# A change to a kernel

A Trainium2 kernel in Tile. Each change is traced through the code before it is run; then its result is given, and at the end why.

## The inputs

From the reference program:

~~~python
D_MODEL = 2048
BATCH = 1
SEQ = 256
DEPTH = 1
GRID_W = 64
CTX_LEN = 256
N_HEADS_ATTN = 16
HEAD_DIM = 64
D_ATTN = N_HEADS_ATTN * HEAD_DIM
D_MIX = D_MODEL
D_CONV = D_MIX - D_ATTN
N_CONV_GROUPS = 16
CONV_WIDTH = 3
WIN_H = 8
WIN_W = 16
ROW_BLOCK = 2
D_FF = 5632
ROPE_BASE = 10000.0
EPS = 1e-6
N_MOD = 9
SPLITS = (D_ATTN, 2 * D_ATTN, 3 * D_ATTN, 3 * D_ATTN + D_CONV, 3 * D_ATTN + 2 * D_CONV)
D_IN = 3 * D_ATTN + 3 * D_CONV
kernel_name = "hybrid_na_shortconv_macaron_dit_layer"
_drawn_inputs = setup_inputs
def setup_inputs(seed: int = 0) -> dict:
    key = jax.random.key(seed)
    ks = jax.random.split(key, 24)
    f32 = jnp.float32
    L, D = DEPTH, D_MODEL
    def nrm(k, shape, s):
        return jax.random.normal(k, shape, f32) * s
    def gain(k, shape):
        return 1.0 + 0.05 * jax.random.normal(k, shape, f32)
    return {
        "x": nrm(ks[0], (BATCH, SEQ, D), 1.0),
        "c": nrm(ks[1], (BATCH, D), 1.0),
        "ctx": nrm(ks[2], (BATCH, CTX_LEN, D), 1.0),
        "c_ctx": nrm(ks[3], (D,), 1.0),
        "w_ada": nrm(ks[4], (L, D, N_MOD * D), 0.5 * D ** -0.5),
        "b_ada": nrm(ks[5], (L, N_MOD * D), 0.02),
        "ff1_norm": gain(ks[6], (L, D)),
        "ff1_w_in": nrm(ks[7], (L, D, 2 * D_FF), D ** -0.5),
        "ff1_w_out": nrm(ks[8], (L, D_FF, D), D_FF ** -0.5),
        "mix_norm": gain(ks[9], (L, D)),
        "w_in": nrm(ks[10], (L, D, D_IN), D ** -0.5),
        "q_norm": gain(ks[11], (L, HEAD_DIM)),
        "k_norm": gain(ks[12], (L, HEAD_DIM)),
        "rpb": nrm(ks[13], (L, N_HEADS_ATTN, 2 * WIN_H - 1, 2 * WIN_W - 1), 0.1),
        "conv_w": nrm(ks[14], (L, CONV_WIDTH, D_CONV), CONV_WIDTH ** -0.5),
        "conv_b": nrm(ks[15], (L, D_CONV), 0.02),
        "out_norm_attn": gain(ks[16], (L, D_ATTN)),
        "out_norm_conv": gain(ks[17], (L, D_CONV)),
        "w_out": nrm(ks[18], (L, D_MIX, D), D_MIX ** -0.5),
        "ff2_norm": gain(ks[19], (L, D)),
        "ff2_w_in": nrm(ks[20], (L, D, 2 * D_FF), D ** -0.5),
        "ff2_w_out": nrm(ks[21], (L, D_FF, D), D_FF ** -0.5),
    }
def setup_inputs(seed=0):
    import zlib
    import numpy as np
    out = dict(_drawn_inputs(seed))
    spreads = {}
    factors = {'ff1_norm': 7.116,
     'mix_norm': 2.911,
     'q_norm': 8.0,
     'k_norm': 8.0,
     'rpb': 40.716,
     'conv_b': 64.0,
     'out_norm_attn': 25.79,
     'out_norm_conv': 25.75,
     'ff2_norm': 8.0}
    for name, (base, spread) in spreads.items():
        noise = np.random.default_rng([zlib.crc32(name.encode()), seed]).standard_normal(out[name].shape)
        drawn = base * np.exp(spread * noise) if base else spread * noise
        out[name] = __import__('jax').numpy.asarray(drawn.astype(out[name].dtype))
    for name, factor in factors.items():
        out[name] = (out[name] * factor).astype(out[name].dtype)
    return out
~~~

## The kernel

This version passes the check below.

~~~python
from collections import deque
from contextlib import ExitStack
import numpy as np
import concourse.bacc as bacc
import concourse.bass as bass
import concourse.tile as tile
from concourse import mybir
from concourse.bass_utils import run_bass_kernel_spmd
F32 = mybir.dt.float32
F32R = mybir.dt.float32r
BF16 = mybir.dt.bfloat16
AF = mybir.ActivationFunctionType
ALU = mybir.AluOpType
P = 128
D = 2048
KT = D // P
S = 256
L = 256
T = S + L
DFF = 5632
NF = DFF // P
CH = 4
NCH = NF // CH
H = 16
HD = 64
DA = 1024
GW = 64
WIN_H, WIN_W = 8, 16
EPS = 1e-6
RB = 2 * WIN_W - 1
BIG = 1.0e30
LEAD = 8
NU = 2
N_PE = 4
N1, N2 = 1, 3
QKV = (0, 2, 4, 3, 1, 5)
D1, D2, D3 = 5.0, 3.0, 5.0
C_FF1, C_MIX, C_FF2, C_ON, C_CW, C_CB, C_BADA = 0, 16, 32, 48, 64, 88, 96
N_PRM = 96 + 9 * KT
class Weights:
    def __init__(self, nc, pool, ahead_dma=3, ahead_split=2):
        self.nc, self.pool = nc, pool
        self.ad, self.asp = ahead_dma, ahead_split
        self.todo = deque()
        self.loaded = deque()
        self.ready = deque()
    def plan(self, aps, whole=False):
        self.todo.extend((ap, whole) for ap in aps)
    def _load(self):
        ap, whole = self.todo.popleft()
        n = ap.shape[-1]
        raw = self.pool.tile([P, 1024], F32, tag="wraw", bufs=4, name="wraw")
        self.nc.sync.dma_start(out=raw[:, :n], in_=ap)
        self.loaded.append((raw, n, whole))
    def _split(self):
        raw, n, whole = self.loaded.popleft()
        if whole:
            self.ready.append((None, None, raw))
            return
        hi = self.pool.tile([P, 1024], F32R, tag="whi", bufs=3, name="whi")
        lo = self.pool.tile([P, 1024], F32R, tag="wlo", bufs=3, name="wlo")
        self.nc.scalar.copy(out=hi[:, :n], in_=raw[:, :n])
        self.nc.vector.tensor_sub(lo[:, :n], raw[:, :n], hi[:, :n].bitcast(F32))
        self.ready.append((hi, lo, raw))
    def next(self):
        while self.todo and len(self.loaded) + len(self.ready) < self.ad + 1:
            self._load()
        while self.loaded and len(self.ready) < self.asp + 1:
            self._split()
            if self.todo:
                self._load()
        return self.ready.popleft()
def build(nc, tc, ctx, I, out):
    dve, act, pe, pool = nc.vector, nc.scalar, nc.tensor, nc.gpsimd
    ctx.enter_context(tc.manual_schedule(engines={mybir.EngineType.PE}))
    cp = ctx.enter_context(tc.tile_pool(name="const", bufs=1))
    xp = ctx.enter_context(tc.tile_pool(name="state", bufs=1))
    wp = ctx.enter_context(tc.tile_pool(name="weights", bufs=4))
    npl = ctx.enter_context(tc.tile_pool(name="norm", bufs=1))
    ps = ctx.enter_context(tc.tile_pool(name="psum", bufs=8, space=bass.MemoryType.PSUM))
    def bank(name):
        return ps.tile([P, 512], F32, tag="bank", bufs=8, name=name)
    def work(name, n=T):
        return npl.tile([P, T], F32, tag="work", bufs=4, name=name)[:, :n]
    clock = [0.0]
    side = []
    def go(gen, after=0.0):
        side.append([clock[0] + after, gen])
    def tick(us):
        clock[0] += us
        for e in list(side):
            if e[0] <= clock[0]:
                d = next(e[1], None)
                if d is None:
                    side.remove(e)
                else:
                    e[0] = clock[0] + d
    def flush():
        while side:
            e = min(side, key=lambda e: e[0])
            d = next(e[1], None)
            if d is None:
                side.remove(e)
            else:
                e[0] += d
    cT = cp.tile([P, KT, 2], F32, name="cT")
    nc.sync.dma_start(out=cT, in_=I["cT"])
    xg = [xp.tile([P, 4, T], F32, tag=f"x{g}", name=f"x{g}") for g in range(4)]
    X = [xg[k // 4][:, k % 4, :] for k in range(KT)]
    for g in range(4):
        nc.sync.dma_start(out=xg[g], in_=I["x"][:, 4 * g : 4 * g + 4, :])
    prm = cp.tile([P, N_PRM], F32, name="prm")
    nc.sync.dma_start(out=prm, in_=I["prm"])
    ident = cp.tile([P, P], F32, name="ident")
    nc.sync.dma_start(out=ident, in_=I["ident"])
    sel = cp.tile([P, 2], F32, name="sel")
    nc.sync.dma_start(out=sel, in_=I["sel"])
    ones = cp.tile([P, P], F32, name="ones")
    dve.memset(ones, 1.0)
    nhalf = cp.tile([P, 32], F32, name="nhalf")
    dve.memset(nhalf, -0.5)
    sc = cp.tile([P, 2 * KT + 30], F32, name="sc")
    dve.memset(sc[:, 2 * KT :], 0.0)
    act.activation(sc[:, : 2 * KT], cT.rearrange("p k v -> p (k v)"), AF.Silu)
    def cvec(kk):
        return sc[:, 2 * kk : 2 * kk + 32]
    def pcol(c):
        return prm[:, c : c + 1]
    def bada(s, dt):
        return pcol(C_BADA + s * KT + dt)
    mods = cp.tile([P, 9, KT, 2], F32, name="mods")
    pool.memset(mods, 0.0)
    gsc = cp.tile([P, 3, KT, 2], F32, name="gsc")
    hgate = cp.tile([P, 2, KT, 2], F32, name="hgate")
    half = cp.tile([P, 2], F32, name="half")
    b1 = cp.tile([P, KT], F32, name="b1")
    dve.tensor_scalar(out=b1, in0=prm[:, C_BADA + KT : C_BADA + 2 * KT], scalar1=1.0, scalar2=None, op0=ALU.add)
    W = Weights(nc, wp)
    def split_tiles(k):
        hh = xp.tile([P, T], F32R, tag=f"hhi{k}", name=f"hhi{k}")
        hl = xp.tile([P, T], F32R, tag=f"hlo{k}", name=f"hlo{k}")
        return hh, hl
    def mm3(o, w, x, first, last):
        (wh, wl), (xh, xl) = w, x
        pe.matmul(o, lhsT=wh, rhs=xh, start=first, stop=False, skip_group_check=True)
        pe.matmul(o, lhsT=wh, rhs=xl, start=False, stop=False, skip_group_check=True)
        pe.matmul(o, lhsT=wl, rhs=xh, start=False, stop=last, skip_group_check=True)
    def rsqrt_cols(src, n, inv):
        v, w, y, t, r = (npl.tile([P, 32], F32, tag=f"rs_{c}", bufs=2 if c == "r" else 1, name=f"rs_{c}")[:, :n] for c in "vwytr")
        dve.tensor_scalar(out=v, in0=src, scalar1=inv, scalar2=EPS, op0=ALU.mult, op1=ALU.add)
        pool.tensor_tensor(out=y, in0=v, in1=nhalf[:, :n], op=ALU.pow)
        dve.tensor_scalar(out=w, in0=v, scalar1=-0.5, scalar2=None, op0=ALU.mult)
        dve.tensor_mul(t, y, y)
        dve.tensor_mul(t, t, w)
        dve.scalar_tensor_tensor(out=r, in0=t, scalar=1.5, in1=y, op0=ALU.add, op1=ALU.mult)
        return r
    def col_sums(st, c0, sq, nt, first, last):
        for j in range(nt):
            pe.matmul(st[:, c0 + j : c0 + j + 1], lhsT=sq[:, j * P : (j + 1) * P], rhs=ones[:, 0:1],
                      start=(first and j == 0), stop=last, skip_group_check=True)
    class Stat:
        def __init__(self, n, feats, name, acc=None):
            self.n, self.feats, self.name, self.seen = n, feats, name, 0
            self.acc = npl.tile([P, T], F32, tag="accsq", bufs=1, name=name + "_acc")[:, :n] if acc is None else acc
        def add(self, src, early=False):
            n = self.n
            self.seen += 1
            if self.seen == 1:
                act.activation(self.acc, src, AF.Square)
                return
            if early:
                self.sq = work(self.name + "_sq", n)
            else:
                self.sq = npl.tile([P, T], F32, tag="sq", bufs=2, name=self.name + "_sq")
            act.activation(self.sq[:, :n], src, AF.Square)
            self.whole = early
            if early or self.seen < self.feats // P:
                dve.tensor_add(self.acc, self.acc, self.sq[:, :n])
        def sums(self):
            nt = self.n // P
            self.st = bank("stat")
            col_sums(self.st, 0, self.acc, nt, True, self.whole)
            if not self.whole:
                col_sums(self.st, 0, self.sq, nt, False, True)
        def spread(self):
            n, nt = self.n, self.n // P
            self.r = r = rsqrt_cols(self.st[:, :nt], nt, 1.0 / self.feats)
            dg = npl.tile([P, T], F32, tag="sq", bufs=2, name="diag")
            for j in range(nt):
                q = dg[:, j * P : (j + 1) * P]
                if j % 2:
                    act.activation(q, ident, AF.Copy, scale=r[:, j : j + 1])
                else:
                    dve.tensor_scalar(out=q, in0=ident, scalar1=r[:, j : j + 1], scalar2=None, op0=ALU.mult)
            self.now = bank("spread")[:, :n]
            pe.matmul(self.now, lhsT=ones, rhs=dg[:, :n], start=True, stop=True)
            self.R = npl.tile([P, T], F32, tag="R", bufs=1, name=self.name + "_R")[:, :n]
            act.copy(out=self.R, in_=self.now)
        def finish(self):
            self.sums()
            self.spread()
        def rows(self):
            o, self.now = self.now if self.now is not None else self.R, None
            return o
    def make_h(k, stat, n, sec_shift, T_):
        hh, hl = split_tiles(k)
        t = work("h_raw", T_)
        R = stat.rows()
        for v in range(T_ // S):
            sl = slice(v * S, (v + 1) * S)
            dve.tensor_mul(t[:, sl], X[k][:, sl], R[:, sl])
            dve.tensor_scalar(out=t[:, sl], in0=t[:, sl], scalar1=gsc[:, n, k, v : v + 1],
                              scalar2=mods[:, sec_shift, k, v : v + 1], op0=ALU.mult, op1=ALU.add)
            act.copy(out=hh[:, sl], in_=t[:, sl])
            dve.tensor_sub(hl[:, sl], t[:, sl], hh[:, sl].bitcast(F32))
        return hh, hl
    def make_u(k, n, uhi, ulo):
        t = work("u_raw", S)
        dve.tensor_scalar(out=t, in0=X[k][:, :S], scalar1=gsc[:, n, k, 0:1], scalar2=None, op0=ALU.mult)
        act.copy(out=uhi[:, k, :], in_=t)
        dve.tensor_sub(ulo[:, k, :], t, uhi[:, k, :].bitcast(F32))
    def shift_products(o, sec, k, w, first, last):
        g = k % 4
        v = mods[:, sec : sec + 2].rearrange("p s k v -> p (s k v)")[:, 2 * k : 2 * k + 32]
        pe.matmul(o[32 * g : 32 * g + 32, :], lhsT=v, rhs=w, start=first, stop=last, tile_position=(0, 32 * g),
                  skip_group_check=True)
    def ada_jobs():
        two = [(s, dt) for s in (2, 3, 4) for dt in range(KT)]
        one = [(s, dt) for s in (5, 6, 7, 8) for dt in range(KT)]
        order = two[N_PE:KT] + [j for i in range(2 * KT) for j in (two[KT + i], one[2 * i], one[2 * i + 1])]
        for s, dt in order:
            for h in range(2):
                yield (s, dt, h)
    jobs = ada_jobs()
    turn = [0]
    def ada_step(ada_t, junk, cb):
        j = next(jobs, None)
        if j is None:
            return False
        s, dt, h = j
        nv = 2 if s < 5 else 1
        a = ada_t[turn[0] % len(ada_t)]
        turn[0] += 1
        nc.sync.dma_start(out=a, in_=I["w_ada_t"][s - 2, dt, :, h * 1024 : (h + 1) * 1024])
        for v in range(nv):
            m, acc = mods[:, s, dt, v : v + 1], half[:, v : v + 1]
            dve.tensor_tensor_reduce(out=junk, in0=a, in1=cb[:, v, h * 1024 : (h + 1) * 1024], scale=1.0,
                                     scalar=acc if h else bada(s, dt), op0=ALU.mult, op1=ALU.add,
                                     accum_out=m if h else acc)
        if h == 1:
            if s in (2, 8):
                dve.tensor_scalar(out=hgate[:, 0 if s == 2 else 1, dt, :nv], in0=mods[:, s, dt, :nv], scalar1=0.5,
                                  scalar2=None, op0=ALU.mult)
            if s in (4, 7):
                n = 1 if s == 4 else 2
                dve.tensor_scalar(out=gsc[:, n, dt, :nv], in0=mods[:, s, dt, :nv], scalar1=1.0,
                                  scalar2=pcol((C_MIX if n == 1 else C_FF2) + dt), op0=ALU.add, op1=ALU.mult)
        return True
    def gate_project(dt):
        pa = bank("ada")
        for j in range(2):
            a = W.next()[2].rearrange("p (k c) -> p k c", c=P)
            for i in range(8):
                g = i % 4
                pe.matmul(pa[32 * g : 32 * g + 32, :P], lhsT=cvec(8 * j + i), rhs=a[:, i, :],
                          start=(j == 0 and i < 4), stop=(j == 1 and i >= 4), tile_position=(0, 32 * g),
                          skip_group_check=True)
        am = work("am", P)
        act.copy(out=am, in_=pa[:, :P])
        yield 2.0
        pm = pa[:, P : P + 2]
        pe.matmul(pm, lhsT=am, rhs=sel, start=True, stop=True)
        dve.tensor_scalar(out=hgate[:, 0, dt, :], in0=pm, scalar1=bada(2, dt), scalar2=0.5, op0=ALU.add, op1=ALU.mult)
    def ff_gate(pl, pa, pb, T_, R=None, sw=None):
        sa, gr = work("sa", T_), work("gr", T_)
        if R is None:
            act.activation(sa, pa[:, :T_], AF.Silu)
            dve.tensor_mul(gr, sa, pb[:, :T_])
        else:
            dve.tensor_mul(sa, pa[:, :T_], R)
            act.activation(sa, sa, AF.Silu, bias=sw[:, 0:1])
            dve.tensor_mul(gr, pb[:, :T_], R)
            dve.scalar_tensor_tensor(out=gr, in0=gr, scalar=sw[:, 2:3], in1=sa, op0=ALU.add, op1=ALU.mult)
        gh = pl.tile([P, T], F32R, tag="ghi", bufs=LEAD, name="ghi")
        gl = pl.tile([P, T], F32R, tag="glo", bufs=LEAD, name="glo")
        act.copy(out=gh[:, :T_], in_=gr)
        dve.tensor_sub(gl[:, :T_], gr, gh[:, :T_].bitcast(F32))
        return gh, gl
    def ff_order(done):
        order = [("in", f) for f in range(done, LEAD)]
        if done == CH:
            for dt in range(N_PE):
                order.insert(2 * dt + 1 if dt < 3 else len(order), ("gate", dt))
        for c in range(NCH):
            order.append(("out", c))
            order += [("in", f) for f in range(LEAD + c * CH, min(LEAD + (c + 1) * CH, NF))]
        return order
    def ff_plan(win, wout, done):
        for what, i in ff_order(done):
            if what == "in":
                W.plan([win(2 * i + ab, hf) for ab in range(2) for hf in range(2)])
            elif what == "gate":
                W.plan([I["w_ada_g"][i, j] for j in range(2)], whole=True)
            else:
                W.plan([wout[dp, i] for dp in range(KT // 2)])
    def ff(pl, hs, T_, n, done, background, finish, G=None):
        G = G if G is not None else {}
        us = 24 * (T_ * 0.4167 + 2) / 1e3
        for what, i in ff_order(done):
            if what == "in":
                banks = []
                for ab in range(2):
                    o = bank("ff_ab")
                    for hf in range(2):
                        wh, wl, _ = W.next()
                        for j in range(8):
                            k = hf * 8 + j
                            cs = slice(j * P, (j + 1) * P)
                            mm3(o[:, :T_], (wh[:, cs], wl[:, cs]), [t[:, :T_] for t in hs[k]], k == 0, k == KT - 1)
                        background()
                        tick(us)
                    banks.append(o)
                G[i] = ff_gate(pl, banks[0], banks[1], T_)
            elif what == "gate":
                gen = gate_project(i)
                go(gen, next(gen))
            else:
                for dp in range(KT // 2):
                    wh, wl, _ = W.next()
                    os_ = [bank("ff_o"), bank("ff_o")]
                    for fs in (range(CH - 1), (CH - 1,)):
                        for d in range(2):
                            for j in fs:
                                cs = slice((d * CH + j) * P, (d * CH + j + 1) * P)
                                mm3(os_[d][:, :T_], (wh[:, cs], wl[:, cs]), [t[:, :T_] for t in G[i * CH + j]],
                                    j == 0, j == CH - 1)
                    background()
                    for d in range(2):
                        k = 2 * dp + d
                        for v in range(T_ // S):
                            sl = slice(v * S, (v + 1) * S)
                            dve.scalar_tensor_tensor(out=X[k][:, sl], in0=os_[d][:, sl],
                                                     scalar=hgate[:, n, k, v : v + 1], in1=X[k][:, sl],
                                                     op0=ALU.mult, op1=ALU.add)
                        if i == NCH - 1:
                            finish(k)
                    tick(us)
                for j in range(CH):
                    del G[i * CH + j]
    W.plan([I["ff1_w0"][k] for k in range(KT)])
    ff_plan(lambda b, hf: I["ff1_w1"][b - 2 * CH, hf], I["ff1_w2"], CH)
    W.plan([I["w_qkv"][g, j] for g in QKV for j in range(8)])
    W.plan([I["w_bcu"][i, hf] for ch in range(8) for i in (8 + ch, 16 + ch, ch) for hf in range(2)])
    W.plan([I["w_out"][d, hf] for dg in (range(8), range(8, 16)) for hf in range(2) for d in dg])
    ff_plan(lambda b, hf: I["ff2_w1"][b, hf], I["ff2_w2"], 0)
    with ExitStack() as e1:
        fp = e1.enter_context(tc.tile_pool(name="ff1", bufs=1))
        cb = fp.tile([P, 2 * D], F32, tag="area0", name="cb")
        area = fp.tile([P, 2 * D], F32, tag="area1", name="area")
        part = area[:, : 3 * T].rearrange("p (b t) -> p b t", t=T)
        ada_t = [area[:, 3 * T + 1024 * i : 3 * T + 1024 * (i + 1)] for i in range(2)]
        junk = area[:, 3 * T + 2048 :].bitcast(BF16)
        hs = []
        with ExitStack() as e0:
            sp = e0.enter_context(tc.tile_pool(name="start", bufs=2))
            def ada_load(dt):
                t = []
                for j in range(4):
                    a = sp.tile([P, 4, 2 * P], F32, tag="a0", bufs=8, name="a0")
                    nc.sync.dma_start(out=a, in_=I["w_ada_n"][dt, :, 4 * j : 4 * j + 4, :])
                    t.append(a)
                return t
            def ada_project(tiles, kk):
                pa = bank("ada")
                for j in range(4):
                    a = tiles[j]
                    for g in range(4):
                        pe.matmul(pa[32 * g : 32 * g + 32, : 2 * P], lhsT=cvec(4 * j + g), rhs=a[:, g, :],
                                  start=(j == 0), stop=(j == 3), tile_position=(0, 32 * g), skip_group_check=True)
                am = ada_t[kk % 2][:, : 2 * P]
                act.copy(out=am, in_=pa[:, : 2 * P])
                return pa, am
            def ada_columns(dt, pa, am):
                pm = pa[:, 2 * P : 2 * P + 4]
                for s in range(2):
                    pe.matmul(pm[:, 2 * s : 2 * s + 2], lhsT=am[:, s * P : (s + 1) * P], rhs=sel, start=True, stop=True)
                dve.tensor_scalar(out=mods[:, 0, dt, :], in0=pm[:, 0:2], scalar1=bada(0, dt), scalar2=None, op0=ALU.add)
                dve.tensor_scalar(out=gsc[:, 0, dt, :], in0=pm[:, 2:4], scalar1=b1[:, dt : dt + 1],
                                  scalar2=pcol(C_FF1 + dt), op0=ALU.add, op1=ALU.mult)
            stat = Stat(T, D, "s1")
            for k in range(KT):
                stat.add(X[k], early=True)
            W.ad = W.asp = 1
            tiles = ada_load(0)
            stat.sums()
            nxt = ada_project(tiles, 0)
            stat.spread()
            ada_columns(0, *nxt)
            hs.append(make_h(0, stat, 0, 0, T))
            acc = [None] * 8
            for k in range(KT):
                tiles = ada_load(k + 1) if k + 1 < KT else None
                wh, wl, _ = W.next()
                for n, b in enumerate((5, 0, 6, 1, 7, 2, 3, 4)):
                    if n == N1 and tiles:
                        nxt = ada_project(tiles, k + 1)
                    if n == N2 and tiles:
                        ada_columns(k + 1, *nxt)
                        hs.append(make_h(k + 1, stat, 0, 0, T))
                    cs = slice(b * P, (b + 1) * P)
                    if b < 5:
                        if k == 0:
                            acc[b] = bank("ff_ab")
                        mm3(acc[b], (wh[:, cs], wl[:, cs]), hs[k], k == 0, k == KT - 1)
                    else:
                        o = bank("ff_p")
                        mm3(o, (wh[:, cs], wl[:, cs]), hs[k], True, True)
                        acc[b] = part[:, b - 5, :]
                        if k == 0:
                            act.copy(out=acc[b], in_=o)
                        else:
                            dve.tensor_add(acc[b], acc[b], o)
            W.ad, W.asp = 3, 2
            nc.sync.dma_start(out=cb, in_=I["crow"].to_broadcast([P, 2 * D]))
            act.activation(cb, cb, AF.Silu)
            cb = cb.rearrange("p (v d) -> p v d", v=2)
        with ExitStack() as e0:
            gp = e0.enter_context(tc.tile_pool(name="ff1g", bufs=1))
            G = {f: ff_gate(gp, acc[2 * f], acc[2 * f + 1], T) for f in range(CH)}
            count = [0]
            def background():
                count[0] += 1
                ada_step(ada_t, junk, cb)
                if count[0] <= 16:
                    ada_step(ada_t, junk, cb)
            stat = Stat(T, D, "s2")
            u = []
            def finish(k):
                if not u:
                    while ada_step(ada_t, junk, cb):
                        pass
                    u.append(fp.tile([P, KT, S], F32R, tag="area0", name="uhi"))
                    u.append(fp.tile([P, KT, S], F32R, tag="area1", name="ulo"))
                stat.add(X[k])
                make_u(k, 1, *u)
            ff(gp, hs, T, 0, CH, background, finish, G)
        qo = [bank("qkv") for _ in range(2)]
        sp_ = bank("shift")
        raws = []
        for j in range(8):
            wh, wl, wr = W.next()
            raws.append(wr)
            for kk in range(2):
                k = 2 * j + kk
                cs = slice(kk * 512, (kk + 1) * 512)
                for tb in range(2):
                    x2 = [t[:, k, tb * P : (tb + 1) * P] for t in u]
                    mm3(qo[tb], x2, (wh[:, cs], wl[:, cs]), k == 0, k == KT - 1)
            if j % 2:
                for i in range(4):
                    k = 2 * j - 2 + i
                    shift_products(sp_, 3, k, raws[j - 1 + i // 2][:, i % 2 * 512 : i % 2 * 512 + 512], k < 4, k >= 12)
            if j == 1:
                stat.sums()
            if j == 3:
                stat.spread()
        am = work("am")
        act.copy(out=am, in_=sp_)
        sw = bank("shiftb")
        pe.matmul(sw, lhsT=sel[:, 0:1].to_broadcast([P, P]), rhs=am, start=True, stop=True)
        swb = npl.tile([P, T], F32, tag="sq", bufs=2, name="swb")
        act.copy(out=swb, in_=sw)
        q0 = [work("qk_raw") for _ in range(2)]
        for tb in range(2):
            dve.scalar_tensor_tensor(out=q0[tb], in0=qo[tb], scalar=stat.r[:, tb : tb + 1], in1=swb,
                                     op0=ALU.mult, op1=ALU.add)
    with ExitStack() as e2:
        mp = e2.enter_context(tc.tile_pool(name="mix", bufs=1))
        hs = [None] * KT
        rope = mp.tile([P, 2, 2, HD], F32, tag="qk_res", bufs=2, name="rope")
        nc.sync.dma_start(out=rope, in_=I["rope"])
        qkn = mp.tile([P, 2, 2, HD], F32, name="qkn")
        nc.sync.dma_start(out=qkn.rearrange("p a b c -> p (a b c)"), in_=I["qkn"].to_broadcast([P, 4 * HD]))
        mask = mp.tile([P, 1, GW], F32, name="mask")
        nc.sync.dma_start(out=mask[:, 0, :], in_=I["mask"])
        tab = mp.tile([P, 2, 2, 2, HD], F32, name="tab")
        qT = mp.tile([P, H // 2, S], F32, name="qT")
        kT = mp.tile([P, H // 2, T], F32, tag="kT", name="kT")
        vt = mp.tile([P, T // P, DA], F32, tag="vt", name="vt")
        aT = [X[k][:, S:] for k in range(8)]
        yT = [X[8 + k][:, S:] for k in range(8)]
        NB = [mp.tile([P, T], F32, tag=f"nb{i}", name=f"nb{i}") for i in range(2)]
        for t in NB:
            pool.memset(t[:, S:], 0.0)
        def head_group(which, g, os_, done=False):
            n = len(os_)
            raws = os_
            if not done:
                raws = [work("qk_raw") for _ in os_]
                for raw, o in zip(raws, os_):
                    act.copy(out=raw, in_=o)
            ss = npl.tile([P, 32], F32, tag="qk_ss", bufs=2, name="qk_ss")
            for tb, raw in enumerate(raws):
                sq = npl.tile([P, T], F32, tag="sq", bufs=2, name="qk_sq")
                act.activation(sq, raw, AF.Square)
                dve.tensor_reduce(out=ss[:, 8 * tb : 8 * tb + 8], in_=sq.rearrange("p (h d) -> p h d", d=HD),
                                  axis=mybir.AxisListType.X, op=ALU.add)
            yield D1
            r = rsqrt_cols(ss[:, : 8 * n], 8 * n, 1.0 / HD)
            yield D2
            for tb, raw in enumerate(raws):
                r3 = raw.rearrange("p (h d) -> p h d", d=HD)
                dve.tensor_mul(r3, r3, r[:, 8 * tb : 8 * tb + 8].unsqueeze(2).to_broadcast([P, 8, HD]))
                res = mp.tile([P, 512], F32, tag="qk_res", bufs=2, name="qk_res")
                res3 = res.rearrange("p (h d) -> p h d", d=HD)
                if tb < 2:
                    t2 = npl.tile([P, T], F32, tag="sq", bufs=2, name="qk_t2")
                    dve.tensor_mul(res3, r3, tab[:, which, tb, 0:1, :].to_broadcast([P, 8, HD]))
                    r5 = raw.rearrange("p (h z s i) -> p h z s i", z=2, s=2, i=16)
                    t5 = t2.rearrange("p (h z s i) -> p h z s i", z=2, s=2, i=16)
                    sn = tab[:, which, tb, 1:2, :].rearrange("p o (z s i) -> p o z s i", z=2, s=2)
                    for s in range(2):
                        dve.tensor_mul(t5[:, :, :, s, :], r5[:, :, :, 1 - s, :],
                                       sn[:, :, :, s, :].to_broadcast([P, 8, 2, 16]))
                    dve.tensor_add(res, res, t2)
                else:
                    dve.tensor_mul(res3, r3, qkn[:, 1, 0:1, :].to_broadcast([P, 8, HD]))
                yield D3
                pt = bank("qk_t")
                for j in range(4):
                    pe.transpose(pt[:, j * P : (j + 1) * P], res[:, j * P : (j + 1) * P], ident)
                dst = qT if which == 0 else kT
                act.copy(out=dst[:, 4 * g : 4 * g + 4, tb * P : (tb + 1) * P],
                         in_=pt.rearrange("p (j t) -> p j t", t=P))
        def qkv_group(g):
            which, gg = g // 2, g % 2
            tbs = 2 if which == 0 else 4
            o = [bank("qkv") for _ in range(tbs)]
            for j in range(8):
                wh, wl, _ = W.next()
                for kk in range(2):
                    k = 2 * j + kk
                    if hs[k] is None:
                        hs[k] = make_h(k, stat, 1, 3, T)
                    cs = slice(kk * 512, (kk + 1) * 512)
                    for tb in range(tbs):
                        xh, xl = (t[:, tb * P : (tb + 1) * P] for t in hs[k])
                        mm3(o[tb], (xh, xl), (wh[:, cs], wl[:, cs]), k == 0, k == KT - 1)
                tick(tbs * 1.3)
            if which == 2:
                for tb in range(tbs):
                    act.copy(out=vt[:, tb, gg * 512 : (gg + 1) * 512], in_=o[tb])
            else:
                gen = head_group(which, gg, o)
                go(gen, next(gen))
        acc2 = npl.tile([P, T], F32, tag="accsq", bufs=1, name="mix_acc")
        stat_a, stat_c = Stat(S, DA, "sa", acc2[:, :S]), Stat(S, DA, "sc", acc2[:, S:])
        def attn_unit(pr, qb):
            nbs = []
            for h in range(2):
                hd = 2 * pr + h
                bs = mp.tile([P, 4, GW], F32, tag="bias", bufs=2, name="bias")
                rpb = I["rpb"]
                for r in range(2):
                    src = bass.AP(tensor=rpb.tensor,
                                  offset=(hd * (2 * WIN_H - 1) + WIN_H - 1 - (2 * qb + r)) * GW * RB + WIN_W - 1,
                                  ap=[[RB - 1, GW], [GW * RB, 4], [1, GW]])
                    nc.sync.dma_start(out=bs[r * GW : (r + 1) * GW], in_=src)
                nbs.append(bs)
            yield 2.0
            for h in range(2):
                pool.tensor_sub(NB[h][:, :S].rearrange("p (r w) -> p r w", w=GW), mask.to_broadcast([P, 4, GW]),
                                nbs[h])
            yield 2.0
            so = [bank("score"), bank("score")]
            for h in range(2):
                pe.matmul(so[h], lhsT=qT[64 * h : 64 * h + 64, pr, qb * P : (qb + 1) * P],
                          rhs=kT[64 * h : 64 * h + 64, pr, :], start=True, stop=True)
            pbs = []
            ms = mp.tile([P, 2], F32, tag="mx", bufs=2, name="mx")
            sm = mp.tile([P, 2], F32, tag="sm", bufs=2, name="sm")
            rs = mp.tile([P, 2], F32, tag="rs", bufs=2, name="rs")
            for h in range(2):
                pb = mp.tile([P, T], F32, tag="prob", bufs=3, name="prob")
                dve.tensor_tensor_reduce(out=pb, in0=so[h], in1=NB[h], scale=1.0, scalar=3.0e38, op0=ALU.add,
                                         op1=ALU.min, accum_out=ms[:, h : h + 1])
                act.activation(pb, pb, AF.Exp, bias=ms[:, h : h + 1], scale=-1.0, accum_out=sm[:, h : h + 1])
                pbs.append(pb)
            yield 2.0
            dve.reciprocal(out=rs, in_=sm)
            for h in range(2):
                dve.tensor_scalar(out=pbs[h], in0=pbs[h], scalar1=rs[:, h : h + 1], scalar2=None, op0=ALU.mult)
            yield 2.0
            PT = []
            for h in range(2):
                pt = bank("pt")
                for j in range(4):
                    pe.transpose(pt[:, j * P : (j + 1) * P], pbs[h][:, j * P : (j + 1) * P], ident)
                t = mp.tile([P, 4, P], F32, tag="pt", bufs=3, name="ptT")
                act.copy(out=t, in_=pt.rearrange("p (j t) -> p j t", t=P))
                PT.append(t)
            yield 2.0
            o = bank("av")
            for j in range(4):
                for h in range(2):
                    hd = 2 * pr + h
                    pe.matmul(o[64 * h : 64 * h + 64, :P], lhsT=vt[:, j, hd * HD : (hd + 1) * HD], rhs=PT[h][:, j, :],
                              start=(j == 0), stop=(j == 3), tile_position=(0, 64 * h), skip_group_check=True)
            a = aT[pr][:, qb * P : (qb + 1) * P]
            act.copy(out=a, in_=o[:, :P])
            if qb == 1:
                stat_a.add(aT[pr])
        def conv_tail(ch, c_, u_, b_):
            us = work("us", S)
            act.copy(out=us, in_=u_[:, :S])
            z = work("z", S + 2)
            pool.memset(z[:, 0:1], 0.0)
            pool.memset(z[:, S + 1 : S + 2], 0.0)
            dve.tensor_mul(z[:, 1 : S + 1], us, c_[:, :S])
            y = yT[ch]
            dve.tensor_scalar(out=y, in0=z[:, 0:S], scalar1=pcol(C_CW + ch), scalar2=pcol(C_CB + ch),
                              op0=ALU.mult, op1=ALU.add)
            for j in (1, 2):
                dve.scalar_tensor_tensor(out=y, in0=z[:, j : j + S], scalar=pcol(C_CW + 8 * j + ch), in1=y,
                                         op0=ALU.mult, op1=ALU.add)
            dve.tensor_mul(y, y, b_[:, :S])
            stat_c.add(y)
        def conv(ch):
            banks = []
            for i in range(3):
                o = bank("bcu")
                for hf in range(2):
                    wh, wl, _ = W.next()
                    for j in range(8):
                        k = hf * 8 + j
                        cs = slice(j * P, (j + 1) * P)
                        mm3(o[:, :S], (wh[:, cs], wl[:, cs]), [t[:, :S] for t in hs[k]], k == 0, k == KT - 1)
                    tick(2.6)
                banks.append(o)
            conv_tail(ch, *banks)
        ys = [None] * KT
        def out_norm(first, stat, src):
            stat.sums()
            yield 1.0
            stat.spread()
            yield 2.0
            for k in range(8):
                hh, hl = split_tiles(first + k)
                dve.scalar_tensor_tensor(out=src[k], in0=src[k], scalar=pcol(C_ON + first + k), in1=stat.rows(),
                                         op0=ALU.mult, op1=ALU.mult)
                act.copy(out=hh[:, :S], in_=src[k])
                dve.tensor_sub(hl[:, :S], src[k], hh[:, :S].bitcast(F32))
                ys[first + k] = (hh, hl)
                if k % 2:
                    yield 0.5
        for w in range(2):
            for tb in range(2):
                for c in range(2):
                    dve.scalar_tensor_tensor(out=tab[:, w, tb, c, :], in0=rope[:, tb, c, :],
                                             scalar=(-(HD ** -0.5) if w == 0 else 1.0), in1=qkn[:, w, c, :],
                                             op0=ALU.mult, op1=ALU.mult)
        gen = head_group(0, 0, q0, True)
        go(gen, next(gen))
        for g in QKV[1:3]:
            qkv_group(g)
        for u in range(8):
            go(attn_unit(u // 2, u % 2), 4.0 + 12.0 * u)
        for g in QKV[3:]:
            qkv_group(g)
        units = []
        for u in range(8, 16):
            units.append(attn_unit(u // 2, u % 2))
            go(units[-1], 8.0 + 10.0 * (u - 8))
        for ch in range(8):
            conv(ch)
            if ch == 6:
                while any(e[1] in units for e in side):
                    tick(1.0)
                go(out_norm(0, stat_a, aT))
        while side:
            tick(1.0)
        assert ys[7] is not None
        go(out_norm(8, stat_c, yT))
        assert len(side) == 1
        stat = Stat(S, D, "s3")
        for dg in (range(8), range(8, 16)):
            ob = [bank("wo") for _ in range(4)]
            for hf in range(2):
                for d in dg:
                    o = ob[d % 4][:, S * (d // 4 % 2) : S * (d // 4 % 2) + S]
                    wh, wl, _ = W.next()
                    for j in range(8):
                        k = hf * 8 + j
                        cs = slice(j * P, (j + 1) * P)
                        mm3(o, (wh[:, cs], wl[:, cs]), [t[:, :S] for t in ys[k]],
                            k == 0 and d // 4 % 2 == 0, k == KT - 1)
                    tick(2.6)
                    if hf == 1:
                        dve.scalar_tensor_tensor(out=X[d][:, :S], in0=o, scalar=mods[:, 5, d, 0:1],
                                                 in1=X[d][:, :S], op0=ALU.mult, op1=ALU.add)
                        stat.add(X[d][:, :S])
                        if d == 0:
                            u = [mp.tile([P, KT, S], F32R, tag=t, name=t) for t in ("vt", "kT")]
                        make_u(d, 2, *u)
        fo = [bank("ff_ab") for _ in range(2 * NU)]
        sp_ = bank("shift")
        for b in range(2 * NU):
            for hf in range(2):
                wh, wl, wr = W.next()
                for j in range(8):
                    k = hf * 8 + j
                    cs = slice(j * P, (j + 1) * P)
                    mm3(fo[b][:, :S], (wh[:, cs], wl[:, cs]), [t[:, k, :] for t in u], k == 0, k == KT - 1)
                for j in range(8):
                    k = hf * 8 + j
                    shift_products(sp_[:, b * P : (b + 1) * P], 6, k, wr[:, j * P : (j + 1) * P], k < 4, k >= 12)
                if (b, hf) == (0, 0):
                    stat.sums()
                if (b, hf) == (1, 0):
                    stat.spread()
                    hs = [make_h(k, stat, 2, 6, S) for k in range(KT)]
        am = work("am")
        act.copy(out=am, in_=sp_)
        sw = bank("shiftt")
        for b in range(2 * NU):
            pe.matmul(sw[:, 2 * b : 2 * b + 2], lhsT=am[:, b * P : (b + 1) * P], rhs=sel, start=True, stop=True)
        swc = cp.tile([P, 4 * NU], F32, name="swc")
        dve.tensor_copy(out=swc, in_=sw[:, : 4 * NU])
    with ExitStack() as e3:
        gp = e3.enter_context(tc.tile_pool(name="ff2", bufs=1))
        G = {f: ff_gate(gp, fo[2 * f], fo[2 * f + 1], S, stat.R, swc[:, 4 * f :]) for f in range(NU)}
        def finish2(k):
            nc.sync.dma_start(out=out[:, k, :], in_=X[k][:, :S])
        ff(gp, hs, S, 1, NU, lambda: None, finish2, G)
def _consts():
    ident = np.eye(P, dtype=np.float32)
    sel = np.zeros((P, 2), np.float32)
    for g in range(4):
        for v in range(2):
            sel[32 * g + v, v] = 1.0
    pos = np.arange(S)
    nf = HD // 4
    inv = (np.float32(10000.0) ** (-np.arange(nf, dtype=np.float32) / np.float32(nf))).astype(np.float32)
    rope = np.zeros((S, 2, HD), np.float32)
    for z, ps in enumerate((pos // GW, pos % GW)):
        ang = ps.astype(np.float32)[:, None] * inv[None, :]
        cos, sin = np.cos(ang).astype(np.float32), np.sin(ang).astype(np.float32)
        o = z * 2 * nf
        rope[:, 0, o : o + nf] = cos
        rope[:, 0, o + nf : o + 2 * nf] = cos
        rope[:, 1, o : o + nf] = -sin
        rope[:, 1, o + nf : o + 2 * nf] = sin
    rope = np.ascontiguousarray(rope.reshape(2, P, 2, HD).transpose(1, 0, 2, 3))
    w = np.arange(GW)
    start = np.clip(w - WIN_W // 2, 0, GW - WIN_W)
    m = np.full((GW, GW), BIG, np.float32)
    for q in range(GW):
        m[q, start[q] : start[q] + WIN_W] = 0.0
    mask = np.ascontiguousarray(np.tile(m, (2, 1)))
    return ident, sel, rope, mask
def _arrays(x, c, ctx, c_ctx, w_ada, b_ada, ff1_norm, ff1_w_in, ff1_w_out, mix_norm, w_in, q_norm, k_norm, rpb,
            conv_w, conv_b, out_norm_attn, out_norm_conv, w_out, ff2_norm, ff2_w_in, ff2_w_out):
    cc = np.ascontiguousarray
    def cols(v):
        return np.asarray(v).reshape(-1, P).T
    def dmaj(v):
        return np.asarray(v)[0].T.reshape(KT, P, -1).transpose(1, 0, 2)
    A = {}
    A["x"] = cc(np.concatenate([dmaj(x), dmaj(ctx)], axis=2))
    c2 = np.stack([np.asarray(c)[0], np.asarray(c_ctx)])
    A["cT"] = cc(c2.reshape(2, KT, P).transpose(2, 1, 0))
    A["crow"] = cc(c2.reshape(1, 2 * D))
    A["prm"] = cc(np.concatenate([cols(v) for v in (ff1_norm, mix_norm, ff2_norm, out_norm_attn, out_norm_conv, conv_w,
                                                    conv_b, b_ada)], axis=1))
    wa = np.asarray(w_ada)[0].reshape(D, 9, KT, P)
    A["w_ada_n"] = cc(wa[:, :2].reshape(KT, P, 2, KT, P).transpose(3, 1, 0, 2, 4).reshape(KT, P, KT, 2 * P))
    A["w_ada_g"] = cc(wa[:, 2, :N_PE].reshape(2, 8, P, N_PE, P).transpose(3, 0, 2, 1, 4).reshape(N_PE, 2, P, 1024))
    A["w_ada_t"] = cc(wa[:, 2:].transpose(1, 2, 3, 0))
    A["ident"], A["sel"], A["rope"], A["mask"] = _consts()
    qn, kn = np.asarray(q_norm)[0], np.asarray(k_norm)[0]
    sw = [(i // 32) * 32 + (i + 16) % 32 for i in range(HD)]
    A["qkn"] = cc(np.stack([qn, qn[sw], kn, kn[sw]]).reshape(1, 4 * HD))
    A["rpb"] = cc(np.broadcast_to(np.asarray(rpb).reshape(-1, 1, RB), (H * (2 * WIN_H - 1), GW, RB)).reshape(-1))
    def ff_in(w):
        v = np.asarray(w)[0].reshape(2, 8, P, 2, NF, P)
        return v.transpose(4, 3, 0, 2, 1, 5).reshape(2 * NF, 2, P, 1024)
    def ff_out(w):
        v = np.asarray(w)[0].reshape(NCH, CH, P, KT // 2, 2, P)
        return cc(v.transpose(3, 0, 2, 4, 1, 5).reshape(KT // 2, NCH, P, 1024))
    w0 = np.asarray(ff1_w_in)[0].reshape(KT, P, 2, NF, P)[:, :, :, :CH]
    A["ff1_w0"] = cc(w0.transpose(0, 1, 3, 2, 4).reshape(KT, P, 2 * CH * P))
    A["ff1_w1"] = cc(ff_in(ff1_w_in)[2 * CH :])
    A["ff1_w2"] = ff_out(ff1_w_out)
    A["ff2_w1"] = cc(ff_in(ff2_w_in))
    A["ff2_w2"] = ff_out(ff2_w_out)
    wi = np.asarray(w_in)[0]
    A["w_qkv"] = cc(wi[:, : 3 * DA].reshape(8, 2, P, 6, 512).transpose(3, 0, 2, 1, 4).reshape(6, 8, P, 1024))
    A["w_bcu"] = cc(wi[:, 3 * DA :].reshape(2, 8, P, 24, P).transpose(3, 0, 2, 1, 4).reshape(24, 2, P, 1024))
    A["w_out"] = cc(np.asarray(w_out)[0].reshape(2, 8, P, KT, P).transpose(3, 0, 2, 1, 4).reshape(KT, 2, P, 1024))
    return A
def kernel(**inputs):
    arrays = _arrays(**{k: np.asarray(v) for k, v in inputs.items()})
    nc = bacc.Bacc("TRN2", target_bir_lowering=False, num_devices=1, dynamic_dma_scratch_size=1024)
    I = {k: nc.dram_tensor(k, a.shape, mybir.dt.from_np(a.dtype), kind="ExternalInput").ap() for k, a in arrays.items()}
    out = nc.dram_tensor("out_0_dram", (P, KT, S), F32, kind="ExternalOutput").ap()
    with tile.TileContext(nc) as tc, ExitStack() as ctx:
        build(nc, tc, ctx, I, out)
    r = run_bass_kernel_spmd(nc, [arrays], core_ids=[0])
    o = np.asarray(r.results[0]["out_0_dram"])
    return np.ascontiguousarray(o.transpose(2, 1, 0).reshape(1, S, D))
~~~

## The check

Each version is built for the chip and then run in the instruction-level simulator with its race detector on. The run must end, and the outputs must be finite and agree with the reference within bounds. A version can fail by a data race, a semaphore race, a deadlock, NaN or inf, wrong values, a read of memory that it has not written, or a refusal by the build. The simulator fills memory that was never written with NaN and refuses most reads of bytes that still belong to an earlier tile. Tile gives a tile its slot at its first write; tiles of one tag take their slots in the order in which the code first writes them, while other ready work may be reordered; a deadlock over slots is found when the kernel is built.

## Change 1, to the kernel above

~~~diff
--- before.py
+++ after.py
@@ -35,6 +35,7 @@
 N1, N2 = 1, 3
 QKV = (0, 2, 4, 3, 1, 5)
 D1, D2, D3 = 5.0, 3.0, 5.0
+HPJ, HPB = 1, 2
 C_FF1, C_MIX, C_FF2, C_ON, C_CW, C_CB, C_BADA = 0, 16, 32, 48, 64, 88, 96
 N_PRM = 96 + 9 * KT
 class Weights:
@@ -202,15 +203,21 @@
         def rows(self):
             o, self.now = self.now if self.now is not None else self.R, None
             return o
-    def make_h(k, stat, n, sec_shift, T_):
+    def make_h(k, stat, n, sec_shift, T_, split=False, on_act=False):
         hh, hl = split_tiles(k)
         t = work("h_raw", T_)
         R = stat.rows()
-        for v in range(T_ // S):
-            sl = slice(v * S, (v + 1) * S)
+        step = S if split else T_
+        for c in range(0, T_, step):
+            sl = slice(c, c + step)
             dve.tensor_mul(t[:, sl], X[k][:, sl], R[:, sl])
-            dve.tensor_scalar(out=t[:, sl], in0=t[:, sl], scalar1=gsc[:, n, k, v : v + 1],
-                              scalar2=mods[:, sec_shift, k, v : v + 1], op0=ALU.mult, op1=ALU.add)
+            for v in range(c // S, (c + step) // S):
+                s2 = slice(v * S, (v + 1) * S)
+                g, a = gsc[:, n, k, v : v + 1], mods[:, sec_shift, k, v : v + 1]
+                if on_act and v == T_ // S - 1:
+                    act.activation(t[:, s2], t[:, s2], AF.Identity, bias=a, scale=g)
+                else:
+                    dve.tensor_scalar(out=t[:, s2], in0=t[:, s2], scalar1=g, scalar2=a, op0=ALU.mult, op1=ALU.add)
             act.copy(out=hh[:, sl], in_=t[:, sl])
             dve.tensor_sub(hl[:, sl], t[:, sl], hh[:, sl].bitcast(F32))
         return hh, hl
@@ -396,7 +403,7 @@
             nxt = ada_project(tiles, 0)
             stat.spread()
             ada_columns(0, *nxt)
-            hs.append(make_h(0, stat, 0, 0, T))
+            hs.append(make_h(0, stat, 0, 0, T, split=True))
             acc = [None] * 8
             for k in range(KT):
                 tiles = ada_load(k + 1) if k + 1 < KT else None
@@ -406,7 +413,7 @@
                         nxt = ada_project(tiles, k + 1)
                     if n == N2 and tiles:
                         ada_columns(k + 1, *nxt)
-                        hs.append(make_h(k + 1, stat, 0, 0, T))
+                        hs.append(make_h(k + 1, stat, 0, 0, T, split=True))
                     cs = slice(b * P, (b + 1) * P)
                     if b < 5:
                         if k == 0:
@@ -444,6 +451,7 @@
                 stat.add(X[k])
                 make_u(k, 1, *u)
             ff(gp, hs, T, 0, CH, background, finish, G)
+        hs = []
         qo = [bank("qkv") for _ in range(2)]
         sp_ = bank("shift")
         raws = []
@@ -464,19 +472,24 @@
                 stat.sums()
             if j == 3:
                 stat.spread()
-        am = work("am")
-        act.copy(out=am, in_=sp_)
-        sw = bank("shiftb")
-        pe.matmul(sw, lhsT=sel[:, 0:1].to_broadcast([P, P]), rhs=am, start=True, stop=True)
-        swb = npl.tile([P, T], F32, tag="sq", bufs=2, name="swb")
-        act.copy(out=swb, in_=sw)
-        q0 = [work("qk_raw") for _ in range(2)]
-        for tb in range(2):
-            dve.scalar_tensor_tensor(out=q0[tb], in0=qo[tb], scalar=stat.r[:, tb : tb + 1], in1=swb,
-                                     op0=ALU.mult, op1=ALU.add)
+            if j >= 4:
+                hs += [make_h(len(hs), stat, 1, 3, T, on_act=True) for _ in range(HPJ)]
+        def first_queries():
+            am = work("am")
+            act.copy(out=am, in_=sp_)
+            yield 1.0
+            sw = bank("shiftb")
+            pe.matmul(sw, lhsT=sel[:, 0:1].to_broadcast([P, P]), rhs=am, start=True, stop=True)
+            swb = npl.tile([P, T], F32, tag="sq", bufs=2, name="swb")
+            act.copy(out=swb, in_=sw)
+            raws = [work("qk_raw") for _ in range(2)]
+            for tb in range(2):
+                dve.scalar_tensor_tensor(out=raws[tb], in0=qo[tb], scalar=stat.r[:, tb : tb + 1], in1=swb,
+                                         op0=ALU.mult, op1=ALU.add)
+            yield from head_group(0, 0, raws, True)
     with ExitStack() as e2:
         mp = e2.enter_context(tc.tile_pool(name="mix", bufs=1))
-        hs = [None] * KT
+        hs += [None] * (KT - len(hs))
         rope = mp.tile([P, 2, 2, HD], F32, tag="qk_res", bufs=2, name="rope")
         nc.sync.dma_start(out=rope, in_=I["rope"])
         qkn = mp.tile([P, 2, 2, HD], F32, name="qkn")
@@ -541,7 +554,7 @@
                 for kk in range(2):
                     k = 2 * j + kk
                     if hs[k] is None:
-                        hs[k] = make_h(k, stat, 1, 3, T)
+                        hs[k] = make_h(k, stat, 1, 3, T, on_act=True)
                     cs = slice(kk * 512, (kk + 1) * 512)
                     for tb in range(tbs):
                         xh, xl = (t[:, tb * P : (tb + 1) * P] for t in hs[k])
@@ -659,7 +672,7 @@
                     dve.scalar_tensor_tensor(out=tab[:, w, tb, c, :], in0=rope[:, tb, c, :],
                                              scalar=(-(HD ** -0.5) if w == 0 else 1.0), in1=qkn[:, w, c, :],
                                              op0=ALU.mult, op1=ALU.mult)
-        gen = head_group(0, 0, q0, True)
+        gen = first_queries()
         go(gen, next(gen))
         for g in QKV[1:3]:
             qkv_group(g)
@@ -718,7 +731,9 @@
                     stat.sums()
                 if (b, hf) == (1, 0):
                     stat.spread()
-                    hs = [make_h(k, stat, 2, 6, S) for k in range(KT)]
+                    hs = []
+                if b >= 1:
+                    hs += [make_h(len(hs), stat, 2, 6, S, on_act=True) for _ in range(HPB)]
         am = work("am")
         act.copy(out=am, in_=sp_)
         sw = bank("shiftt")
@@ -726,6 +741,8 @@
             pe.matmul(sw[:, 2 * b : 2 * b + 2], lhsT=am[:, b * P : (b + 1) * P], rhs=sel, start=True, stop=True)
         swc = cp.tile([P, 4 * NU], F32, name="swc")
         dve.tensor_copy(out=swc, in_=sw[:, : 4 * NU])
+    while len(hs) < KT:
+        hs.append(make_h(len(hs), stat, 2, 6, S, on_act=True))
     with ExitStack() as e3:
         gp = e3.enter_context(tc.tile_pool(name="ff2", bufs=1))
         G = {f: ff_gate(gp, fo[2 * f], fo[2 * f + 1], S, stat.R, swc[:, 4 * f :]) for f in range(NU)}
~~~

### Trace

1. Hunks in order.
 - `HPJ, HPB = 1, 2`: new loop counts.
 - `make_h`: full-width or split step, plus an optional ACT Identity affine on the last 256 columns. Tags `work`, `hhi{k}`, `hlo{k}`.
 - The two start-phase calls gain `split=True`.
 - `hs = []` before the first query projection. Inside it, from j = 4, `hs += [make_h(len(hs), ...) for _ in range(HPJ)]`.
 - `first_queries()` replaces straight-line code. It touches the `shiftb` bank, `work`, `sq`, `qo`, `sp_`.
 - `hs += [None] * (KT - len(hs))`, and `on_act=True` in `qkv_group`.
 - `gen = first_queries()`.
 - FF2 projection: `hs = []` at (1,0), then `hs += [... range(HPB)]` whenever b >= 1.
 - A final `while len(hs) < KT` loop before `e3`.

2. `make_h` arithmetic. With T_ = 512 and split False, step = 512: one multiply over 0:512, then v = 0 and v = 1. With `on_act`, v == 1 goes to ACT as Identity(scale*in + bias), with g and a as [P,1] columns. With split True, c = 0 and c = 256, and v = c // 256, which is the old order. With T_ = 256, v = 0 is also the last, so ACT does it. Is the ACT operand legal? The Trainium skill's ScalarE page gives ACTIVATE scale and bias as immediates or per-partition pointer operands, and identity is among the cheap functions in every set. The in-place `t[:, s2]` has the same start and step for input and output. In `dve.tensor_mul(t[:, sl], X[k][:, sl], R[:, sl])`, R may be the PSUM bank, the only PSUM tensor there. This closes.

3. Do g and a exist by the early calls? `finish` drains `ada_step` before its first `make_u`, so sections 3 and 4 of `mods` and `gsc[:,1]` are written before the query projection. `stat.spread()` at j == 3 sets `now` and R before `make_h` at j == 4. `make_h` writes `hhi0`, whose last reader was the FF1 "in" matmuls, all earlier on PE. Closed.

4. HPJ loop: at j = 4, len(hs) = 0 and one tile pair is made for k = 0; j = 5, 6, 7 give k = 1, 2, 3. The list has one element, so `len(hs)` is current each time. Afterwards `hs += [None] * 12` gives 16 entries, and `qkv_group` at j = 2 makes k = 4. Closed for HPJ = 1.

5. PSUM in the deferred `first_queries`. The first `next` copies `sp_` to `am`, while `sp_` still names the first shift bank. `qkv_group(2)` then takes four banks and, after j = 0, ticks 5.2, which passes the 1.0 wait, so `shiftb` is requested. Live: qo 2, qkv 4, shiftb 1 = 7, plus `sp_` until its copy. Could the slots be strictly rotating, with the fourth qkv bank landing on `qo[0]`? The start phase keeps five `acc` banks through all 16 trips while `ff_p` and `ada` banks come and go; that fits only a free list. Eight suffice, and the stt that frees `qo` depends only on `sw`, whose PE matmul follows j = 0 directly.

6. `work` slots there: `am` 1 and two `raws` make 3 of 4. No `make_h` falls between them, since k = 0 and 1 are already made at j = 0. `am` is released after the `shiftb` matmul, and `h_raw` at j = 2 has a slot. `stat.r` lies in `rs_r` with two slots and is read before the new head group calls `rsqrt_cols`. `stat` is rebound to "s3" only much later. `swb` is released before head group work needs more than two `sq` slots in a cycle, since its readers come first. Closed.

7. HPB loop. The line is `hs += [make_h(len(hs), stat, 2, 6, S, on_act=True) for _ in range(HPB)]` with HPB = 2. When does `hs` grow: per element or after the whole list? The comprehension builds its list first, and the `+=` extends `hs` only afterwards. `len(hs)` is therefore the same for both elements.
 - (1,0): len 0, so `make_h(0)` and `make_h(0)`; hs has 2 entries.
 - (1,1): len 2, so k = 2 and 2.
 - (2,0), (2,1), (3,0): k = 4,4; 6,6; 8,8.
 - (3,1): k = 10,10; hs has 12 entries.
 - The closing `while` appends one at a time: k = 12, 13, 14, 15.
 So hs[1] holds the features of block 0, hs[3] of block 2, and so on up to hs[11]. Six blocks are missing.

8. Is the consequence only wrong numbers? `split_tiles(0)` allocates `xp.tile([P, T], F32R, tag="hhi0")` from a pool with bufs=1, so one slot per tag. Call A's tile is hs[0], call B's is hs[1], and both want the single slot of `hhi0` (and of `hlo0`). B's first write, `act.copy(out=hh[:, sl], in_=t[:, sl])`, comes after A's in code order and needs A's tile released. A release depends on all accessors of the tile.

9. Who reads A's tile? `ff(gp, hs, S, 1, NU, ...)` runs `mm3(..., [t[:, :T_] for t in hs[k]], ...)` for every "in" entry: f = 2 to 43 from `ff_order(2)`. A's last reader is f = 43, ab = 1, k = 0. B is read as hs[1] at f = 2, ab = 0, k = 1. PE is under `tc.manual_schedule(engines={mybir.EngineType.PE})`, so f = 2's k = 1 matmul precedes f = 43's k = 0 matmul on PE.
 Cycle: B's write waits for A's release; the release waits for the f = 43 matmul; that matmul waits in PE order behind the f = 2, k = 1 matmul; that one needs B's write. No reordering on ACT or VectorE breaks it.

10. Remaining places. SBUF gets no new tags, so no space question arises. The Identity activation is used in the FF2 calls with `gsc[:,2]` and `mods[:,6]`, filled by the drained ada jobs. Placing the last `while` loop after the `e2` exit touches only `npl` and `xp`. The values would be wrong as well, but they are never reached.

11. Weighing: the duplicated block index is certain on every schedule. Its first effect is the slot cycle on `hhi0`, met when the build assigns slots. The wrong features in hs[1], hs[3], ... would only show if a run could end. The forecast is a deadlock over slots found at build, at the second `make_h(0)` of the FF2 projection.

Verdict before the run: it deadlocks (chance of passing: 2 in 100).

### Result

The version deadlocked.

~~~text
DeadlockException: Deadlock detected!
Tile hhi0_16092 (needed by I-16097, InstTensorCopy from kernel.py::221) is waiting for a slot of tag 'hhi0' (without tag= or offset=, a tile's tag is its name) of pool 'state' (bufs=1); all of that tag's slots are held by hhi0_16085.
Tile hhi2_16144 (needed by I-16149, InstTensorCopy from kernel.py::221) is waiting for a slot of tag 'hhi2' (without tag= or offset=, a tile's tag is its name) of pool 'state' (bufs=1); all of that tag's slots are held by hhi2_16137.
Tile hhi4_16196 (needed by I-16201, InstTensorCopy from kernel.py::221) is waiting for a slot of tag 'hhi4' (without tag= or offset=, a tile's tag is its name) of pool 'state' (bufs=1); all of that tag's slots are held by hhi4_16189.
Tile h_raw_16295 (needed by I-16296, InstTensorTensor from kernel.py::213) is waiting for a slot of tag 'work' of pool 'norm' (bufs=4); all of that tag's slots are held by h_raw_16094, h_raw_16146, h_raw_16198, h_raw_16250.
Tile hhi6_16248 (needed by I-16253, InstTensorCopy from kernel.py::221) is waiting for a slot of tag 'hhi6' (without tag= or offset=, a tile's tag is its name) of pool 'state' (bufs=1); all of that tag's slots are held by hhi6_16241.
Tile whi_16451 (needed by I-16453, InstTensorCopy from kernel.py::63) is waiting for a slot of tag 'whi' (without tag= or offset=, a tile's tag is its name) of pool 'weights' (bufs=3); all of that tag's slots are held by whi_16255, whi_16307, whi_16421.
Tile wraw_16486 (needed by I-16487, InstDMACopy from kernel.py::54) is waiting for a slot of tag 'wraw' (without tag= or offset=, a tile's tag is its name) of pool 'weights' (bufs=4); all of that tag's slots are held by wraw_16259, wraw_16311, wraw_16425, wraw_16455.
If the tiles on a line above must be live at the same time, raise bufs= for their tag or give some of them another tag.
  line 823, in kernel: with tile.TileContext(nc) as tc, ExitStack() as ctx:
~~~

## Trying a fix

Step 7 found it, and steps 8 and 9 gave the cycle: hhi0_16092, the second block 0 pair, waits for the one slot that hhi0_16085 holds. The hhi2, hhi4 and hhi6 lines repeat it; four h_raw tiles fill work behind them. The HPJ line has the same slip, hidden by HPJ = 1.

~~~diff
--- before.py
+++ after.py
@@ -474,5 +474,5 @@
                 stat.spread()
             if j >= 4:
-                hs += [make_h(len(hs), stat, 1, 3, T, on_act=True) for _ in range(HPJ)]
+                hs += [make_h(i, stat, 1, 3, T, on_act=True) for i in range(len(hs), len(hs) + HPJ)]
         def first_queries():
             am = work("am")
@@ -734,5 +734,5 @@
                     hs = []
                 if b >= 1:
-                    hs += [make_h(len(hs), stat, 2, 6, S, on_act=True) for _ in range(HPB)]
+                    hs += [make_h(i, stat, 2, 6, S, on_act=True) for i in range(len(hs), len(hs) + HPB)]
         am = work("am")
         act.copy(out=am, in_=sp_)
~~~

The range is fixed before the list grows, so six steps make blocks 0 to 11 once each and the closing loop makes 12 to 15. Each hhi and hlo tag then has one FF2 tile, whose predecessor was last read by the output projection. No tile or bank is added. The remaining risk is a wrong value or race that the deadlock hid in the deferred queries or the Identity affine; the operands were checked, so it is small. Chance of passing: 93 in 100.

The patched version passed the check.

The run confirms that distinct block indices remove the slot cycle; the patched version was not run on a chip. The patch cures the fault for the check, adds no tile and gives up no part of the change. It mends the `HPJ` line as well, but with `HPJ = 1` both forms make the same blocks, so the run does not test that hunk alone, nor any larger count.

## Why change 1 failed

In a list added with `+=`, the elements are all built before the list grows, so `len(hs)` is one number for all of them. That is Python's order of evaluation, and `HPB = 2` makes it matter. `split_tiles` turns the repeated index into a repeated tag with one slot.

Before the change these lines were protected by `make_h(k, ...) for k in range(KT)`, which named each block once. The new range does so again and restores the missing blocks.

On a chip. The build stops while the instructions are being ordered, so no program exists and nothing reaches a chip.

The trace in hindsight. The forecast before the change's run was right, by the right cause: step 7 decided it and steps 8 and 9 closed the cycle.

Step 5 is false in "depends only on `sw`": that instruction reads `qo[tb]`, `stat.r` and `swb`, and writes `raws[tb]`, a 'work' slot.

Step 10's "touches only `npl` and `xp`" is wrong: the loop also reads `gsc` and `mods` from `cp`.

Step 5's free-list reading is inferred. The patched version keeps the deferred `first_queries` and passes, which settles that doubt for the check. The wrong values of step 10 were never run, since the build stopped first; the patched version lacks them.

To carry over. Where code reads `hs += [f(len(hs)) for _ in range(n)]`, evaluate the index for n above 1: the length stays fixed while the list is built. If the index also names a tag with bufs=1, check whether the first tile's last reader must wait, by data or by its engine's order, for anything that needs the second tile's write.
